# A change to a kernel

A Trainium2 kernel in raw Bass. Each change is traced through the code before it is run; then its result is given, and at the end why.

## The inputs

From the reference program:

~~~python
D_MODEL = 1024
BATCH = 1
SEQ = 256
DEPTH = 2
N_MEM = 256
EPS = 1e-6
ROPE_THETA = 10000.0
ATT_HEADS = 8
ATT_KV_HEADS = 2
ATT_HEAD_DIM = D_MODEL // ATT_HEADS
IDX_HEADS = 4
IDX_DIM = 64
TOPK_MAX = 256
Q_BLOCK = 128
GDN_HEADS = 8
GDN_DK = 128
GDN_DV = 128
CONV_K = 4
CHUNK = 64
XATT_HEADS = 4
XATT_HEAD_DIM = D_MODEL // XATT_HEADS
FF_DIM = -(-8 * D_MODEL // (3 * 256)) * 256
A_Q = ATT_HEADS * ATT_HEAD_DIM
A_KV = ATT_KV_HEADS * ATT_HEAD_DIM
I_Q = IDX_HEADS * IDX_DIM
I_K = IDX_DIM
I_W = IDX_HEADS
B_QK = GDN_HEADS * GDN_DK
B_V = GDN_HEADS * GDN_DV
B_QKV = 2 * B_QK + B_V
B_A = GDN_HEADS
B_B = GDN_HEADS
G_A = A_Q
G_B = B_V
IN_SPLITS = (A_Q, A_KV, A_KV, I_Q, I_K, I_W, B_QKV, B_A, B_B, G_A, G_B)
IN_COLS = A_Q + 2 * A_KV + I_Q + I_K + I_W + B_QKV + B_A + B_B + G_A + G_B
kernel_name = "hybrid_dsa_gdn_parallel_block"
_drawn_inputs = setup_inputs
def setup_inputs(seed: int = 0) -> dict:
    key = jax.random.key(seed)
    ks = jax.random.split(key, 24)
    f32 = jnp.float32
    def dense(k, shape, fan_in):
        return jax.random.normal(k, shape, f32) * (fan_in ** -0.5)
    def gain(k):
        return 1.0 + 0.02 * jax.random.normal(k, (DEPTH, D_MODEL), f32)
    x = jax.random.normal(ks[0], (BATCH, SEQ, D_MODEL), f32)
    mem = jax.random.normal(ks[1], (BATCH, N_MEM, D_MODEL), f32)
    offsets = jax.random.randint(ks[2], (BATCH, 1), 0, 1024, dtype=jnp.int32)
    positions = offsets + jnp.arange(SEQ, dtype=jnp.int32)[None, :]
    dt = jnp.exp(jax.random.uniform(ks[6], (DEPTH, GDN_HEADS), f32,
                                    jnp.log(0.001), jnp.log(0.1)))
    return {
        "x": x,
        "mem": mem,
        "positions": positions,
        "norm_mix_pre": gain(ks[3]),
        "w_in": dense(ks[4], (DEPTH, D_MODEL, IN_COLS), D_MODEL),
        "conv_w": 0.5 * jax.random.normal(ks[5], (DEPTH, CONV_K, B_QKV), f32),
        "a_log": jnp.log(jax.random.uniform(ks[7], (DEPTH, GDN_HEADS), f32, 1.0, 16.0)),
        "dt_bias": dt + jnp.log(-jnp.expm1(-dt)),
        "gdn_norm": 1.0 + 0.02 * jax.random.normal(ks[8], (DEPTH, GDN_DV), f32),
        "w_out": dense(ks[9], (DEPTH, A_Q, D_MODEL), A_Q),
        "norm_mix_post": gain(ks[10]),
        "norm_x_pre": gain(ks[11]),
        "norm_mem": gain(ks[12]),
        "w_xq": dense(ks[13], (DEPTH, D_MODEL, D_MODEL), D_MODEL),
        "w_xkv": dense(ks[14], (DEPTH, D_MODEL, 2 * D_MODEL), D_MODEL),
        "w_xo": dense(ks[15], (DEPTH, D_MODEL, D_MODEL), D_MODEL),
        "norm_x_post": gain(ks[16]),
        "norm_ffn_pre": gain(ks[17]),
        "w_gu": dense(ks[18], (DEPTH, D_MODEL, 2 * FF_DIM), D_MODEL),
        "w_down": dense(ks[19], (DEPTH, FF_DIM, D_MODEL), FF_DIM),
        "norm_ffn_post": gain(ks[20]),
    }
def setup_inputs(seed=0):
    import zlib
    import numpy as np
    out = dict(_drawn_inputs(seed))
    spreads = {}
    factors = {'norm_x_pre': 3.009, 'norm_x_post': 2.948, 'norm_ffn_post': 3.622}
    for name, (base, spread) in spreads.items():
        noise = np.random.default_rng([zlib.crc32(name.encode()), seed]).standard_normal(out[name].shape)
        drawn = base * np.exp(spread * noise) if base else spread * noise
        out[name] = __import__('jax').numpy.asarray(drawn.astype(out[name].dtype))
    for name, factor in factors.items():
        out[name] = (out[name] * factor).astype(out[name].dtype)
    return out
~~~

## The kernel

This version passes the check below. Parts that the changes do not touch are left out, as marked.

~~~python
from contextlib import ExitStack
import numpy as np
import concourse.bass as bass
from concourse import mybir
ALU = mybir.AluOpType
ACT = mybir.ActivationFunctionType
AX_X = mybir.AxisListType.X
F32 = mybir.dt.float32
F32R = mybir.dt.float32r
BF16 = mybir.dt.bfloat16
I32 = mybir.dt.int32
P = 128
D = 1024
KT = D // P
S = 256
TILES = S // P
DEPTH = 2
# ... lines 18 to 30 left out
SIZES = dict(q=HEADS * DH, k=KV_HEADS * DH, v=KV_HEADS * DH, iq=IDX_HEADS * IDX_DIM, ik=IDX_DIM, iw=IDX_HEADS,
             bq=D, bk=D, bv=D, ba=G_HEADS, bb=G_HEADS, ga=D, gb=D)
# ... lines 33 to 38 stand in the diff
    first, more = layer == 0, layer + 1 < DEPTH
    return (
# ... lines 41 to 43 left out
        + ([("xk", 2, 1)] if first else []) + both("xk", 3) + both("xv", 0) + [("xv", 1, 0)]
        + both("out", *range(4))
# ... lines 46 to 52 stand in the diff
FIRST_AT = [sum(key[0] < layer for key in ORDER) for layer in range(DEPTH + 1)]
RAWS, HIGHS = 5, 4
TOTAL = len(ORDER)
HALF_AT = {key: n for n, key in enumerate(ORDER)}
BLOCK = 32
# ... lines 58 to 62 left out
C_INV_I, C_SGN_A, C_SGN_I, C_ONE, C_EPS, C_NEGHALF = (C_INV_A + n for n in range(1, 7))
# ... lines 64 to 82 left out
        self.after = {}
        self.layer = 0
class Steps:
    def __init__(self, plan, sem, name):
        self.plan, self.sem, self.name, self.count = plan, sem, name, 0
    def mark(self, what):
        self.count += 1
        self.plan.marks[self.name, self.plan.layer, what] = self.count
        return 1
    def at(self, layer, what):
        return self.sem, self.plan.marks.get((self.name, layer, what), 1)
def program(nc, plan, x_in, mem_in, pos_in, weights, params, pre_gains, post_gains, consts, consts_b, m_dram, t_dram, out):
    with ExitStack() as ctx:
        top = [SBUF_START]
        def sb(name, cols, dt=F32, at=None, skip=0):
            start = top[0] if at is None else places[at.name] + 4 * skip
            t = nc.alloc_sbuf_tensor_at(f"sb_{name}", [P, cols], dt, offset=start, align_bytes=32)
            places[t.name] = start
            size = -(-cols * (2 if dt == BF16 else 4) // 32) * 32
            top[0] = max(top[0], start + size)
            assert top[0] <= SBUF_END, top[0]
            return t
        places = {}
        def steps(name):
            return Steps(plan, ctx.enter_context(nc.semaphore(name)), name)
        def sem(name):
            return ctx.enter_context(nc.semaphore(name))
        raw_t = sb("raw", RAWS * HALF)
        low_t = sb("low", RAWS * HALF, F32R, raw_t)
        high_t = sb("high", HIGHS * HALF, F32R)
# ... lines 113 to 115 left out
        vx_t = sb("vx", D * TILES)
# ... lines 117 to 123 left out
        y_t = sb("y", D * TILES)
        gates_t = sb("gates", 2 * D * TILES)
        conv_t = sb("conv", 3 * D * TILES)
        th_t = sb("th", 1024)
        sq_t = sb("sq", 1024)
        decay_t = sb("decay", 2048)
        attn_t = sb("attn", 2048)
        m_t = sb("m", 2048)
# ... lines 132 to 141 left out
        after_t = sb("after", P, F32R)
        g_round_t = sb("g_round", 16, F32R)
        g_high_t, g_low_t = sb("g_high", 2048, F32R, vx_t), sb("g_low", 2048, F32R, attn_t)
# ... lines 145 to 151 stand in the diff
        feat = lambda t: t[:, 0:D * TILES].rearrange("p (k t) -> p k t", t=S)
        mem_feat, kx, y = feat(mem_feat_t), feat(kx_t), feat(y_t)
        h = feat(h_high_t), feat(h_low_t)
# ... lines 155 to 161 stand in the diff
        after = const_t[:, C_AFTER:C_AFTER + P]
        upto = const_t[:, C_UPTO:C_UPTO + P]
        idx_bias = const_t[:, C_IDXBIAS:C_IDXBIAS + P]
        one = const_t[:, C_ONE:C_ONE + 1]
# ... lines 166 to 171 left out
        th = th_t[:, :].rearrange("p (b n) -> p b n", b=2)
        sq = sq_t[:, :].rearrange("p (b n) -> p b n", b=2)
# ... lines 174 to 185 left out
        ff_tok = ra_t[:, 0:512]
# ... lines 187 to 238 left out
        raw_loaded = [sem(f"raw_loaded_{k}") for k in range(RAWS)]
        high_ready = sem("high_ready")
        low_ready = [sem(f"low_ready_{k}") for k in range(RAWS)]
# ... lines 242 to 248 left out
        slots = steps("slots")
        mem_high_ready, mem_low_ready = sem("mem_high_ready"), sem("mem_low_ready")
        dve_part, act_part = steps("dve_part"), steps("act_part")
        pe_t = steps("pe_transposed")
# ... lines 253 to 256 left out
        pe_out = steps("pe_out_tile0")
# ... lines 258 to 263 left out
        act_ff = steps("act_ff")
        dve_norm = steps("dve_norm")
        dve_rope = steps("dve_rope")
        dve_gate = steps("dve_gate")
        dve_idx = steps("dve_idx")
        dve_conv = steps("dve_conv")
# ... lines 270 to 275 stand in the diff
        pool_gdn = steps("pool_gdn")
        pre_loaded = sem("pre_loaded")
# ... lines 278 to 282 left out
        def bank(what):
            return psum[:, plan.banks.get((plan.layer, what), 0), :]
# ... lines 285 to 292 left out
        def y_tile(c):
            return psum[:, 4 + 2 * c:6 + 2 * c, :].rearrange("p b n -> p (b n)")
        def cols(ap, n):
            m = ap.shape[-1]
# ... lines 297 to 315 stand in the diff
            if layer + 1 == DEPTH and part in ("gate", "up") and i == 0:
# ... lines 317 to 324 stand in the diff
        def pool_low(n):
            return not vector_low(n)
# ... lines 327 to 330 left out
        def ahead(what, extra):
            return plan.after.get((plan.layer, what), 0) + extra
# ... lines 333 to 354 left out
        def _(pe):
# ... lines 356 to 365 left out
            for layer in range(DEPTH):
# ... lines 367 to 370 left out
                def mark(done, what):
                    plan.after[layer, what] = used[0]
                    return done.mark(what)
                def claim(what, reader, banks=range(7), turns=True):
                    b = min(banks, key=lambda b: ((b - turn[0]) % 8))
                    if turns:
                        turn[0] = (b + 1) % 8
                    if b in last:
                        pe.wait_ge(*last[b][0].at(layer, last[b][1]))
                    last[b] = reader
                    plan.banks[layer, what] = b
                    return psum[:, b, :]
                def weights_here(n):
                    assert n == used[0]
                    used[0] = n + 1
                    pe.wait_ge(low_ready[n % RAWS], n // RAWS + 1)
                    return high[:, n % HIGHS, :], low[:, n % RAWS, :]
                def product(out, a, b, start, stop, **kw):
                    pe.matmul(out, a[0], b[0], start=start, stop=False, **kw)
                    pe.matmul(out, a[0], b[1], start=False, stop=False, **kw)
                    return pe.matmul(out, a[1], b[0], start=False, stop=stop, **kw)
                def pick(parts, f):
                    return f(parts[0]), f(parts[1])
                def wide_half(o, n, act, waits={}):
                    w = weights_here(n)
                    for k in range(KT):
                        if k in waits:
                            pe.wait_ge(*waits[k])
                        mm = product(o, pick(w, lambda t: t[:, k * P:(k + 1) * P]), pick(act, lambda t: t[:, k, :]), k == 0, k == KT - 1)
                    return mm
                def wide(key, act, reader, banks=range(7), waits={}):
                    o = claim(key, reader, banks)
                    for b in range(2):
                        mm = wide_half(o[:, b * S:(b + 1) * S], HALF_AT[(layer,) + key + (b,)], act, {} if b else waits)
                        mm.then_inc(slots.sem, mark(slots, key if b else (key, "first")))
                def keys_half(i, b, at):
                    o = claim(("xk", i, b), (act_copy, ("xk", i, b)), (at,))
                    wide_half(o[:, 0:S], HALF_AT[layer, "xk", i, b], mem_gain).then_inc(slots.sem, mark(slots, ("xk", i, b)))
# ... lines 409 to 420 left out
                        mm.then_inc(slots.sem, mark(slots, (part, i) if b else ((part, i), "first")))
# ... lines 422 to 432 left out
                                mm.then_inc(slots.sem, mark(slots, (part, i) if b else ((part, i), "first")))
# ... lines 434 to 447 left out
                                    mm.then_inc(slots.sem, mark(slots, (part, i) if b else ((part, i), "first")))
# ... lines 449 to 454 left out
                def norm_transposes(which, between=None):
                    for c in range(TILES):
                        if which == "ffn" and between is None:
                            keep_busy(WARM_NORM[c], 1)
                        for half in range(2):
# ... lines 460 to 463 left out
                            pe.wait_ge(*dve_norm.at(layer, ("xn", which, c, half)))
# ... lines 465 to 469 left out
                            tr.then_inc(pe_t.sem, mark(pe_t, what))
# ... lines 471 to 484 stand in the diff
                wide_half(o[:, 0:S], HALF_AT[layer, "small", 0, 0], h).then_inc(slots.sem, mark(slots, ("small", 0)))
                wide(("k", 0), h, (dve_rope, "k"))
# ... lines 487 to 490 left out
                tr.then_inc(pe_t.sem, mark(pe_t, "small_tok"))
# ... lines 492 to 853 left out
                if layer + 1 < DEPTH:
                    next_done, next_at = [0], [claim(("nk", 0), (act_copy, ("nk", 0)), (2,)), None]
                    def next_keys(n):
                        for s in range(next_done[0], next_done[0] + n):
# ... lines 858 to 864 left out
                            if k == KT - 1:
                                mm.then_inc(slots.sem, mark(slots, ("nk", 0) if half else (("nk", 0), "first")))
# ... lines 867 to 891 stand in the diff
                                mm.then_inc(pe_out.sem, mark(pe_out, ("down", c, half)))
                def first_slot():
                    gate_up = {}
                    w = {}
                    def turned(c):
                        for half in range(2):
                            pe.wait_ge(*dve_norm.at(layer, ("xn", "ffn", c, half)))
# ... lines 899 to 912 left out
                    def high_here(key, b):
                        n = HALF_AT[layer, key, 0, b]
                        pe.wait_ge(high_ready, n + 1)
# ... lines 916 to 923 stand in the diff
                        four("gate", 0, b, 0, 0)
                        weights_here(HALF_AT[layer, "gate", 0, b])
# ... lines 926 to 928 left out
                    for b in range(2):
                        pe.wait_ge(*dve_part.at(layer, ("h_low", "ffn", 0, b)))
# ... lines 931 to 943 left out
                        four("gate", 1, b, 1, 0).then_inc(slots.sem, mark(slots, ("gate", 0) if b else (("gate", 0), "first")))
                    weights_here(HALF_AT[layer, "up", 0, 1])
                    four("up", 0, 1, 0, 1)
                    for b in range(2):
                        four("up", 1, b, 0, 0)
                        four("up", 1, b, 0, 1)
                        four("up", 1, b, 1, 0).then_inc(slots.sem, mark(slots, ("up", 0) if b else (("up", 0), "first")))
# ... lines 951 to 963 stand in the diff
                    for half in range(2):
                        pe.wait_ge(*act_part.at(layer, ("h", "ffn", 1, half)))
                        for k in range(4 * half, 4 * half + 4):
                            pe.matmul(o[:, 0:S], w[0][:, k * P:(k + 1) * P], h[0][:, k, :], start=(k == 0), stop=False)
                    weights_here(n)
                    for k in range(KT):
                        pe.matmul(o[:, 0:S], w[1][:, k * P:(k + 1) * P], h[0][:, k, :], start=False, stop=False)
                    for half in range(2):
                        pe.wait_ge(*dve_part.at(layer, ("h_low", "ffn", 1, half)))
                        for k in range(4 * half, 4 * half + 4):
                            mm = pe.matmul(o[:, 0:S], w[0][:, k * P:(k + 1) * P], h[1][:, k, :], start=False, stop=(k == KT - 1))
# ... lines 975 to 996 stand in the diff
            act.dma_start(param_t[:, :], params[0]).then_inc(param_loaded, 16)
            for c in range(TILES):
                act.wait_ge(mem_loaded[c], 16)
                nc.scalar.activation(xn[:, c, :], mem_block(kx_t)[:, c, :], ACT.Square, scale=D ** -0.5, accum_out=ss[:, c:c + 1]).then_inc(mem_act, 1)
            act.dma_start(pre_gain_t[:, :], pre_gains[0:1, :].broadcast_to([P, D])).then_inc(pre_loaded, 16)
# ... lines 1002 to 1005 left out
            done = [0]
# ... lines 1007 to 1016 left out
            for layer in range(DEPTH):
                plan.layer = layer
                high_parts = lambda upto: highs(act, done, upto + HIGHS - 3)
# ... lines 1020 to 1077 left out
                def post_and_pre_norm(part, product, row, which):
                    start = 512
                    if product != "down":
                        half_squares(part, product)
# ... lines 1082 to 1093 stand in the diff
                        else:
                            act.wait_ge(*slots.at(layer, (product, LAST[product])))
# ... lines 1096 to 1190 left out
                        .then_inc(act_conv.sem, act_conv.mark(("tanh", j)))
# ... lines 1192 to 1196 left out
                        .then_inc(act_conv.sem, act_conv.mark(("sq", j)))
# ... lines 1198 to 1353 left out
                    norms_by_tile()
                act.wait_ge(*dve_part.at(layer, ("h_low", "ffn", 1, 1)))
# ... lines 1356 to 1377 stand in the diff
            act.wait_ge(gain_loaded, 16 * 3 * DEPTH)
        @block.gpsimd
        def _(pool):
# ... lines 1381 to 1386 left out
            done = [0]
# ... lines 1388 to 1390 left out
            for layer in range(DEPTH):
# ... lines 1392 to 1405 left out
                def postnorm(part, product, between=None):
                    if product != "down":
                        low_parts(ahead((product, 1), 2))
                        for c in range(TILES):
                            pool.wait_ge(*act_norm.at(layer, ("ss2a", part, c)))
                            nc.gpsimd.tensor_tensor(more[:, c:c + 1], ss2a[:, c:c + 1], eps_col, ALU.add)\
                                .then_inc(pool_norm.sem, pool_norm.mark(("half", part, c)))
                    for c in range(TILES):
# ... lines 1414 to 1420 stand in the diff
                        else:
                            low_parts(ahead(product, 1 if part == "x" else 2) - (HIGHS - 3 if between else 0))
                        pool.wait_ge(*pool_norm.at(layer, ("half", part, c)))
                        rsqrt(ss2[:, c:c + 1], rs2[:, c:c + 1], act_norm, ("ss2", part, c), ("post", part, c), more[:, c:c + 1])
                prenorm("mix")
                pool.wait_ge(*dve_norm.at(layer, ("xn", "mix", 1, 1)))
# ... lines 1427 to 1453 left out
                pool.wait_ge(*dve_norm.at(layer, ("xn", "ffn", 1, 1)))
# ... lines 1455 to 1460 stand in the diff
        def _(dve):
# ... lines 1462 to 1474 left out
            done = [0]
# ... lines 1476 to 1510 left out
            for layer in range(DEPTH):
                plan.layer = layer
                def link(ins, done, name):
                    ins.then_inc(done.sem, done.mark(name))
                    dve.wait_ge(*done.at(layer, name))
# ... lines 1516 to 1531 left out
                    norm_tile("ffn", 0)
# ... lines 1533 to 1553 left out
                def postnorm(part, product, row, final=False, between=None):
                    start = 512
                    def scale_first(c):
                        dve.wait_ge(*act_norm.at(layer, ("ss2a", part, c)))
                        V.tensor_tensor(y_tile(c)[:, 0:start], y_tile(c)[:, 0:start], gain_t[:, 0:start], ALU.mult)\
                            .then_inc(dve_norm.sem, dve_norm.mark(("scaled_a", part, c)))
                    if product != "down":
                        low_parts(ahead((product, 1), 4 if between else 2))
                        dve.wait_ge(gain_loaded, 16 * (3 * layer + row + 1))
                        for c in range(TILES):
# ... lines 1564 to 1574 stand in the diff
                        dve.wait_ge(*dve_norm.at(layer, ("scaled", part, c)))
                        dve.wait_ge(*pool_norm.at(layer, ("post", part, c)))
                        for half in range(2):
# ... lines 1578 to 1590 stand in the diff
                    tmp = rope_tmp[:, buf, 0:blocks * S].rearrange("p (b t) -> p b t", b=blocks)
                    low_parts(ahead(key, 2))
                    dve.wait_ge(*slots.at(layer, key))
# ... lines 1594 to 1631 left out
                link(V.tensor_tensor(ga_t, ga_t, ga_r, ALU.mult), dve_gate, "t2")
# ... lines 1633 to 1701 left out
                        .then_inc(dve_conv.sem, dve_conv.mark(("silu", j)))
# ... lines 1703 to 1909 left out
                else:
                    postnorm("x", "xo", 1, between=norms_by_tile)
                    h_low("ffn", 0)
                    low_parts(ahead("xo", 3))
# ... lines 1914 to 1937 stand in the diff
def mem_block(t):
    return t[:, :].rearrange("p (c d) -> p c d", c=TILES)
def flat(ap):
    return ap.rearrange("p a b -> p (a b)")
# ... lines 1942 to 1964 left out
    for layer in range(DEPTH):
        w_in = w["w_in"][layer]
        part = lambda name: w_in[:, COL[name]:COL[name] + SIZES[name]]
# ... lines 1968 to 1972 left out
        for n, (at, name, i, b) in enumerate(ORDER):
# ... lines 1974 to 1993 left out
    for layer in range(DEPTH):
# ... lines 1995 to 2003 left out
    for layer in range(DEPTH):
# ... lines 2005 to 2026 left out
~~~

## The check

Each version is built for the chip and then run in the instruction-level simulator with its race detector on. The run must end, and the outputs must be finite and agree with the reference within bounds. A version can fail by a data race, a semaphore race, a deadlock, NaN or inf, wrong values, a read of memory that it has not written, or a refusal by the build. The simulator fills memory that was never written with NaN and refuses most reads of bytes that still belong to an earlier tile.

## Change 1, to the kernel above

~~~diff
--- before.py
+++ after.py
@@ -33,6 +33,10 @@
 COL = dict(zip(SIZES, np.cumsum([0] + list(SIZES.values())[:-1]).tolist()))
 HALF = KT * P
 FF_SLOTS = FF // 256
+UNITS = FF_SLOTS - 1
+P_BANK = {1: 1, 6: 2, 7: 3, 2: 4, 3: 5, 4: 6, 5: 7}
+A11, A21, A12, A22, S1, S2, S3, S4 = range(8)
+T1, T3, T2, T4 = range(4)
 TOKENWISE = IDX_HEADS + 2 * G_HEADS
 both = lambda part, *which: [(part, i, b) for i in which for b in range(2)]
 def stream_of(layer):
@@ -46,7 +50,9 @@
         + [("xv", 1, 1)] + both("xv", 2) + [("xv", 3, 0), ("xv", 3, 1)]
         + both("xq", *range(4)) + both("xo", *range(4))
         + (both("nk", 0) if more else [])
-        + [step for i in range(FF_SLOTS) for step in both("gate", i) + both("up", i) + (both("down", i - 1) if i else [])]
+        + [step for i in range(FF_SLOTS) for step in (both("gate", i) + both("up", i) if i == 0 else
+                                                  [("gate", i, 0), ("up", i, 0)] + (both("down", i - 1) if i > 1 else [])
+                                                  + [("gate", i, 1), ("up", i, 1)] + (both("down", 0) if i == 1 else []))]
         + both("down", FF_SLOTS - 1)
     )
 ORDER = [(layer,) + key for layer in range(DEPTH) for key in stream_of(layer)]
@@ -145,7 +151,10 @@
         gain_t = sb("post_gain", D, F32, rc_t)
         y_high_t, y_low_t = sb("y_high", D * TILES, F32R, rb_t), sb("y_low", D * TILES, F32R, decay_t)
         ox_high_t, ox_low_t = sb("ox_high", D * TILES, F32R, attn_t), sb("ox_low", D * TILES, F32R, m_t)
-        ff_t = sb("ff", 2 * 3 * 512, F32R, gates_t)
+        ff_t = [sb(f"ff_{n}", 2 * D, F32R, t) for n, t in enumerate((gates_t, vx_t))]
+        ws_raw_t = [sb(f"ws_raw_{n}", 4 * 512, F32, t) for n, t in enumerate((conv_t, decay_t))]
+        ws_low_t = [sb(f"ws_low_{n}", 4 * 512, F32R, t) for n, t in enumerate((conv_t, decay_t))]
+        ws_high_t = [sb("ws_high_0", 4 * 512, F32R, conv_t, 4 * 512), sb("ws_high_1", 4 * 512, F32R, attn_t)]
         psum = ctx.enter_context(nc.psum_tensor("psum", [P, 8, 512], F32))
         raw, high, low = (t[:, :].rearrange("p (r n) -> p r n", n=HALF) for t in (raw_t, high_t, low_t))
         x = x_t[:, :].rearrange("p (c d) -> p c d", c=TILES)
@@ -155,7 +164,11 @@
         mem_gain = feat(mem_high_t), feat(mem_low_t)
         y_parts = feat(y_high_t), feat(y_low_t)
         ox = feat(ox_high_t), feat(ox_low_t)
-        ff = tuple(ff_t[:, n:n + 3 * 512].rearrange("p (r k t) -> p r k t", r=3, k=2) for n in (0, 3 * 512))
+        ff = [tuple(t[:, n:n + D].rearrange("p (m t) -> p m t", t=P) for n in (0, D)) for t in ff_t]
+        ff_all = y_t[:, 0:D].rearrange("p (m t) -> p m t", t=P)
+        ws_raw, ws_high, ws_low = ([t[:, :].rearrange("p (m n) -> p m n", n=512) for t in both_sets] for both_sets in (ws_raw_t, ws_high_t, ws_low_t))
+        s1, u2, u3, u4 = (m_t[:, 512 * n:512 * n + 512] for n in range(4))
+        c22 = y_t[:, 1024:1536]
         vx = vx_t[:, :].rearrange("p (c d) -> p c d", c=TILES)
         rope = rope_t[:, :].rearrange("p (w t) -> p w t", w=4)
         ident = const_t[:, C_IDENT:C_IDENT + P]
@@ -270,6 +283,7 @@
         dve_att = steps("dve_att")
         dve_gdn = steps("dve_gdn")
         dve_ff = steps("dve_ff")
+        act_t, dve_t, pool_t, pe_down = steps("act_t"), steps("dve_t"), steps("pool_t"), steps("pe_down")
         pool_norm = steps("pool_norm")
         x_ready = sem("x_ready")
         table = sem("table")
@@ -297,19 +311,24 @@
             return ap.unsqueeze(2).broadcast_to([P, m, n])
         def heads(ap, m):
             return ap.unsqueeze(1).broadcast_to([P, m, ap.shape[-1]])
+        def width(n):
+            return HALF // 2 if ORDER[n][1] == "down" and ORDER[n][2] < UNITS and ORDER[n][3] == 0 else HALF
+        def pair_half(part, i, b):
+            at = 0 if part == "gate" else S
+            return psum[:, 3 if (i, b) == (1, 1) else 0, at:at + S]
         def highs(act, done, upto):
             for n in range(done[0], min(upto, TOTAL)):
                 act.wait_ge(raw_loaded[n % RAWS], 16 * (n // RAWS + 1))
                 if n >= HIGHS:
                     act.wait_ge(slots.sem, n - HIGHS + 1)
-                nc.scalar.activation(high[:, n % HIGHS, :], raw[:, n % RAWS, :], ACT.Copy).then_inc(high_ready, 1)
+                nc.scalar.activation(high[:, n % HIGHS, 0:width(n)], raw[:, n % RAWS, 0:width(n)], ACT.Copy).then_inc(high_ready, 1)
                 done[0] = n + 1
         def lows(eng, done, upto, mine):
             for n in range(done[0], min(upto, TOTAL)):
                 k = n % RAWS
                 if mine(n):
                     eng.wait_ge(high_ready, n + 1)
-                    eng.tensor_tensor(low[:, k, :], raw[:, k, :], high[:, n % HIGHS, :].bitcast(F32), ALU.subtract).then_inc(low_ready[k], 1)
+                    eng.tensor_tensor(low[:, k, 0:width(n)], raw[:, k, 0:width(n)], high[:, n % HIGHS, 0:width(n)].bitcast(F32), ALU.subtract).then_inc(low_ready[k], 1)
                 done[0] = n + 1
         def vector_low(n):
             layer, part, i, b = ORDER[n]
@@ -317,8 +336,10 @@
                 return True
             if part == "gate" and i == 0:
                 return b == 0
-            if part in ("gate", "up", "down") and i not in (3, 4, 5):
+            if part == "up" and i == 0:
                 return n % 2 == 1
+            if part == "down":
+                return True
             if layer > 0 and (part, i, b) in (("xk", 1, 1), ("xk", 2, 0), ("xk", 2, 1)):
                 return True
             return n in (0, 2, 3) or (part, i, b) in (("xv", 2, 0), ("xv", 2, 1), ("xv", 3, 0), ("xo", 3, 1), ("nk", 0, 1))
@@ -471,14 +492,18 @@
                 for i in range(2 if layer == 0 else 0):
                     wide(("xk", i), mem_gain, (act_copy, ("xk", i)), range(4), {} if i else {k: (mem_low_ready, KT * layer + k + 1) for k in range(KT)})
                 if layer > 0:
-                    keys_half(1, 0, 0)
-                    keys_half(1, 1, 1)
-                    keys_half(2, 0, 2)
+                    pe.wait_ge(*act_ff.at(layer - 1, "s1"))
+                    keys_half(1, 0, 1)
+                    pe.wait_ge(*dve_ff.at(layer - 1, "u2"))
+                    keys_half(1, 1, 2)
+                    pe.wait_ge(*dve_ff.at(layer - 1, "u3"))
+                    keys_half(2, 0, 3)
                 norm_transposes("mix")
                 if layer == 0:
                     keys_half(2, 0, 2)
                 else:
-                    keys_half(2, 1, 3)
+                    pe.wait_ge(*dve_ff.at(layer - 1, ("c", 1, 1)))
+                    keys_half(2, 1, 0)
                 pe.wait_ge(*dve_part.at(layer, ("h_low", "mix", 1, 0)))
                 wide(("iq", 0), h, (dve_rope, "iq"), (4,), waits={4: dve_part.at(layer, ("h_low", "mix", 1, 1))})
                 o = claim(("small", 0), (dve_rope, "ik"), (5,))
@@ -867,25 +892,46 @@
                         next_done[0] += n
                     norm_transposes("ffn", lambda c, half: next_keys(((12, 0), (2, 1))[c][half]))
                     next_keys(1)
-                def down(i):
+                def feature_block(part, i, b):
+                    if part == "gate":
+                        if (i, b) == (1, 0):
+                            claim("pairs", (dve_ff, ("ff", UNITS, 1)), (0,), False)
+                        elif (i, b) == (1, 1):
+                            claim("pair beside", (dve_ff, ("ff", 1, 1)), (3,), False)
+                        else:
+                            pe.wait_ge(*dve_ff.at(layer, ("ff", i, 0) if b else ("ff", i - 1, 0 if i == 2 else 1)))
+                    wide_half(pair_half(part, i, b), HALF_AT[layer, part, i, b], h).then_inc(slots.sem, mark(slots, (part, i, b)))
+                def times(i, p, a, w, n):
+                    return product(psum[:, P_BANK[p], :], pick(ff[i % 2], lambda t: t[:, a, :]), pick(w, lambda t: t[:, n * 512:(n + 1) * 512]),
+                                   i == 0, i == UNITS - 1 and p in (1, 5, 6, 7))
+                def down_rows(i):
+                    if i == 0:
+                        for p, b in P_BANK.items():
+                            claim(("p", p), (dve_norm, ("x", "ffn", 1, 1)), (b,), False)
                     pe.wait_ge(*dve_part.at(layer, ("ff_low", i)))
-                    for k in range(2):
-                        w = weights_here(HALF_AT[layer, "down", i, k])
-                        for c in range(TILES):
-                            for half in range(2):
-                                mm = product(down_banks[half][c], pick(ff, lambda t: t[:, i % 3, k, c * P:(c + 1) * P]),
-                                             pick(w, lambda t: t[:, half * 512:(half + 1) * 512]), i == 0 and k == 0, False)
-                        mm.then_inc(slots.sem, mark(slots, ("down", i) if k else (("down", i), "first")))
+                    w = weights_here(HALF_AT[layer, "down", i, 0])
+                    times(i, 1, A11, w, 0).then_inc(slots.sem, mark(slots, (("down", i), "first")))
+                    w = weights_here(HALF_AT[layer, "down", i, 1])
+                    times(i, 2, A12, w, 0)
+                    times(i, 3, S4, w, 1).then_inc(slots.sem, mark(slots, ("down", i)))
+                def down_sums(i):
+                    t = ws_high_t[i % 2][:, :], ws_low_t[i % 2][:, :]
+                    pe.wait_ge(*pool_t.at(layer, ("low", i)))
+                    times(i, 5, S1, t, T1)
+                    times(i, 7, S3, t, T3)
+                    pe.wait_ge(*dve_t.at(layer, ("low", i)))
+                    times(i, 6, S2, t, T2).then_inc(pe_down.sem, mark(pe_down, ("p6", i)))
+                    times(i, 4, A22, t, T4).then_inc(pe_down.sem, mark(pe_down, ("sums", i)))
                 def down_end(i):
                     pe.wait_ge(*dve_part.at(layer, ("ff_low", i)))
-                    w = []
+                    w = [weights_here(HALF_AT[layer, "down", i, k]) for k in range(2)]
+                    claim(("p", 0), (dve_ff, ("c", 1, 1)), (0,), False)
                     for c in range(TILES):
                         for half in range(2):
+                            b = 0 if (c, half) == (1, 1) else 4 + 2 * c + half
                             for k in range(2):
-                                if c == 0 and half == 0:
-                                    w.append(weights_here(HALF_AT[layer, "down", i, k]))
-                                mm = product(down_banks[half][c], pick(ff, lambda t: t[:, i % 3, k, c * P:(c + 1) * P]),
-                                             pick(w[k], lambda t: t[:, half * 512:(half + 1) * 512]), False, k == 1)
+                                mm = product(psum[:, b, :], pick(ff[i % 2], lambda t: t[:, 2 * k + c, :]),
+                                             pick(w[k], lambda t: t[:, half * 512:(half + 1) * 512]), b == 0 and k == 0, k == 1)
                                 if c == 1 and half == 1:
                                     mm.then_inc(slots.sem, mark(slots, ("down", i) if k else (("down", i), "first")))
                             if (c, half) != (1, 1):
@@ -916,8 +962,8 @@
                         w[key, b] = high[:, n % HIGHS, :], low[:, n % RAWS, :]
                     turned(0)
                     keep_busy(2, 1)
-                    gate_up["gate"] = claim(("gate", 0), (dve_ff, ("silu", 0)), range(4))
-                    gate_up["up"] = claim(("up", 0), (dve_ff, ("ff", 0)), range(4))
+                    gate_up["gate"] = claim(("gate", 0), (dve_ff, ("silu", 0)), (3,))
+                    gate_up["up"] = claim(("up", 0), (dve_ff, ("ff", 0)), (2,))
                     for b in range(2):
                         high_here("gate", b)
                         pe.wait_ge(*act_part.at(layer, ("h", "ffn", 0, b)))
@@ -951,13 +997,13 @@
                 def ff_transposes():
                     what = ("ff_t", 0)
                     pe.wait_ge(*dve_ff.at(layer, ("ff", 0)))
-                    o = claim(what, (dve_part, ("ff_low", 0)), range(4))
+                    o = claim(what, (dve_ff, ("ff_copied", 0)), (1,))
                     for k in range(2):
                         for c in range(TILES):
                             tr = pe.transpose(o[:, k * S + c * P:k * S + (c + 1) * P], ff_tok[:, c * 256 + k * P:c * 256 + (k + 1) * P], ident)
                     tr.then_inc(pe_t.sem, mark(pe_t, what))
                 def first_gate():
-                    o = claim(("gate", 0), (dve_ff, ("silu", 0)), range(4))
+                    o = claim(("gate", 0), (dve_ff, ("silu", 0)), (3,))
                     n = HALF_AT[layer, "gate", 0, 0]
                     pe.wait_ge(high_ready, n + 1)
                     w = high[:, n % HIGHS, :], low[:, n % RAWS, :]
@@ -975,22 +1021,24 @@
                     mm.then_inc(slots.sem, mark(slots, (("gate", 0), "first")))
                     wide_half(o[:, S:2 * S], HALF_AT[layer, "gate", 0, 1], h).then_inc(slots.sem, mark(slots, ("gate", 0)))
                 by_tile = layer + 1 == DEPTH
-                for i in range(FF_SLOTS):
-                    if i == 0 and by_tile:
-                        first_slot()
-                    elif i == 0:
-                        first_gate()
-                    else:
-                        wide(("gate", i), h, (dve_ff, ("silu", i)), (2,) if i == 1 and by_tile else range(4))
-                    if i == 1 and by_tile:
+                if by_tile:
+                    first_slot()
+                else:
+                    first_gate()
+                    wide(("up", 0), h, (dve_ff, ("ff", 0)), (1,))
+                for i in range(1, FF_SLOTS):
+                    feature_block("gate", i, 0)
+                    if by_tile and i == 1:
                         ff_transposes()
-                    if i > 0 or not by_tile:
-                        wide(("up", i), h, (dve_part, ("ff_low", i)), range(4))
-                    if i == 0:
-                        down_banks = y_banks("down")
-                    else:
-                        down(i - 1)
-                down_end(FF_SLOTS - 1)
+                    feature_block("up", i, 0)
+                    if i > 1:
+                        down_rows(i - 1)
+                    feature_block("gate", i, 1)
+                    feature_block("up", i, 1)
+                    if i == 1:
+                        down_rows(0)
+                    down_sums(i - 1)
+                down_end(UNITS)
         @block.scalar
         def _(act):
             act.dma_start(const_t[:, 0:N_FIRST], consts[:, 0:N_FIRST]).then_inc(consts_loaded, 16)
@@ -1082,12 +1130,12 @@
                     for c in range(TILES):
                         if product == "down":
                             if c == 0:
-                                high_parts(ahead((product, 0, 0), 1))
-                            act.wait_ge(*pe_out.at(layer, (product, c, 0)))
+                                high_parts(ahead((product, UNITS), 1))
+                            act.wait_ge(*dve_ff.at(layer, ("c", c, 0)))
                             nc.scalar.activation(junk(c)[:, 0:512], y_tile(c)[:, 0:512], ACT.Square, scale=D ** -0.5, accum_out=ss2a[:, c:c + 1])\
                                 .then_inc(act_norm.sem, act_norm.mark(("ss2a", part, c)))
-                        if product == "down" and c == 0:
-                            act.wait_ge(*pe_out.at(layer, (product, 0, 1)))
+                        if product == "down":
+                            act.wait_ge(*dve_ff.at(layer, ("c", c, 1)))
                         elif c == 0:
                             high_parts(ahead(product, 1 if part == "x" else 2))
                             act.wait_ge(*pe_out.at(layer, product))
@@ -1356,22 +1404,45 @@
                 if layer + 1 < DEPTH:
                     load_pre_gain(3)
                     copy(flat(kx[:, 0:2, :]), bank(("nk", 0)), slots, ("nk", 0), act_copy, ("nk", 0))
-                for i in range(FF_SLOTS):
-                    high_parts(ahead(("gate", i), 1 if i == 0 and layer + 1 == DEPTH else 3))
-                    act.wait_ge(*slots.at(layer, ("gate", i)))
+                high_parts(ahead(("gate", 0), 1 if layer + 1 == DEPTH else 3))
+                act.wait_ge(*slots.at(layer, ("gate", 0)))
+                nc.scalar.activation(th[:, 0, :], bank(("gate", 0)), ACT.Tanh, scale=0.5).then_inc(act_ff.sem, act_ff.mark(("tanh", 0)))
+                high_parts(ahead(("up", 0), 3))
+                def ff_high(i):
+                    blocks_here = 8 if i < UNITS else 4
                     if i >= 2:
-                        act.wait_ge(*dve_ff.at(layer, ("silu", i - 2)))
-                    nc.scalar.activation(th[:, i % 2, :], bank(("gate", i)), ACT.Tanh, scale=0.5).then_inc(act_ff.sem, act_ff.mark(("tanh", i)))
-                    high_parts(ahead(("up", i), 3))
-                    if i >= 3:
-                        act.wait_ge(*slots.at(layer, ("down", i - 3)))
-                    turned = i == 0 and layer + 1 == DEPTH
-                    if turned:
-                        act.wait_ge(*pe_t.at(layer, ("ff_t", 0)))
-                    else:
-                        act.wait_ge(*dve_ff.at(layer, ("ff", i)))
-                    nc.scalar.activation(ff[0][:, i % 3, :, :].rearrange("p k t -> p (k t)"), bank(("ff_t", 0) if turned else ("up", i)), ACT.Copy)\
-                        .then_inc(act_part.sem, act_part.mark(("ff", i)))
+                        act.wait_ge(*pe_down.at(layer, ("sums", i - 2)))
+                        act.wait_ge(*slots.at(layer, ("down", i - 2)))
+                    act.wait_ge(*dve_ff.at(layer, ("sums", i) if i < UNITS else ("ff", i, 1)))
+                    nc.scalar.activation(ff[i % 2][0][:, 0:blocks_here, :], ff_all[:, 0:blocks_here, :], ACT.Copy).then_inc(act_part.sem, act_part.mark(("ff", i)))
+                def tanh(i, b):
+                    act.wait_ge(*slots.at(layer, ("up", i, b)))
+                    act.wait_ge(*dve_ff.at(layer, ("silu", i - 1, b) if i > 1 else ("silu", 0)))
+                    nc.scalar.activation(th[:, b, 0:S], pair_half("gate", i, b), ACT.Tanh, scale=0.5).then_inc(act_ff.sem, act_ff.mark(("tanh", i, b)))
+                def sums_high(i):
+                    for n, name in ((0, "first"), (2, "second")):
+                        act.wait_ge(*dve_t.at(layer, (name, i)))
+                        nc.scalar.activation(ws_high[i % 2][:, n:n + 2, :], ws_raw[i % 2][:, n:n + 2, :], ACT.Copy).then_inc(act_t.sem, act_t.mark((name, i)))
+                ff_high(0)
+                highs(act, done, HALF_AT[layer, "down", 0, 1] + 1)
+                sums_high(0)
+                for i in range(1, FF_SLOTS):
+                    base = HALF_AT[layer, "gate", i, 0]
+                    highs(act, done, base + 5)
+                    tanh(i, 0)
+                    highs(act, done, base + 6)
+                    if i == 1:
+                        tanh(1, 1)
+                    highs(act, done, base + 8)
+                    highs(act, done, base + 9)
+                    if i > 1:
+                        tanh(i, 1)
+                    highs(act, done, base + 10)
+                    ff_high(i)
+                    if i < UNITS:
+                        sums_high(i)
+                act.wait_ge(*slots.at(layer, (("down", UNITS - 1), "first")))
+                nc.scalar.activation(s1, psum[:, P_BANK[1], :], ACT.Copy).then_inc(act_ff.sem, act_ff.mark("s1"))
                 post_and_pre_norm("ffn", "down", None, None)
             act.wait_ge(param_loaded, 16 * DEPTH)
             act.wait_ge(pre_loaded, 16 * 3 * DEPTH)
@@ -1414,7 +1485,7 @@
                         if between and c == 1:
                             between()
                         if product == "down":
-                            low_parts(ahead((product, 0, 0), 2))
+                            low_parts(ahead((product, UNITS), 2))
                             pool.wait_ge(*act_norm.at(layer, ("ss2a", part, c)))
                             nc.gpsimd.tensor_tensor(more[:, c:c + 1], ss2a[:, c:c + 1], eps_col, ALU.add)\
                                 .then_inc(pool_norm.sem, pool_norm.mark(("half", part, c)))
@@ -1455,6 +1526,14 @@
                 if layer + 1 < DEPTH:
                     gate0 = HALF_AT[layer, "gate", 0, 0]
                     pool.wait_ge(low_ready[gate0 % RAWS], gate0 // RAWS + 1)
+                for i in range(1, FF_SLOTS):
+                    lows(nc.gpsimd, done, HALF_AT[layer, "up", i, 0] + 1, pool_low)
+                    pool.wait_ge(*act_t.at(layer, ("first", i - 1)))
+                    pool.wait_ge(*dve_t.at(layer, ("t2", i - 1)))
+                    n = (i - 1) % 2
+                    nc.gpsimd.tensor_tensor(ws_low[n][:, 0:2, :], ws_raw[n][:, 0:2, :], ws_high[n][:, 0:2, :].bitcast(F32), ALU.subtract)\
+                        .then_inc(pool_t.sem, pool_t.mark(("low", i - 1)))
+                    lows(nc.gpsimd, done, HALF_AT[layer, "up", i, 1] + 1, pool_low)
                 postnorm("ffn", "down")
                 low_parts(FIRST_AT[layer + 1] + 2)
         @block.vector
@@ -1564,11 +1643,15 @@
                             scale_first(c)
                         low_parts(ahead(product, 0 if between else 2))
                     else:
-                        low_parts(ahead((product, 0, 0), 2))
                         dve.wait_ge(gain_loaded, 16 * (3 * layer + row + 1))
                     for c in range(TILES):
                         if product == "down":
+                            if c == 0:
+                                between(0, 0)
+                                between(0, 1)
                             scale_first(c)
+                            if c == 0:
+                                between(1, 0)
                         dve.wait_ge(*act_norm.at(layer, ("ss2", part, c)))
                         V.tensor_tensor(y_tile(c)[:, start:D], y_tile(c)[:, start:D], gain_t[:, start:D], ALU.mult)\
                             .then_inc(dve_norm.sem, dve_norm.mark(("scaled", part, c)))
@@ -1578,13 +1661,15 @@
                             to = slice(512 * half, 512 * half + 512)
                             ins = V.scalar_tensor_tensor(out=x[:, c, to], in0=y_tile(c)[:, to], scalar=rs2[:, c:c + 1], in1=x[:, c, to],
                                                          op0=ALU.mult, op1=ALU.add)
+                            if product == "down" and (c, half) == (0, 0):
+                                between(1, 1)
                             if final:
                                 ins.then_inc(x_ready, 1)
                             else:
                                 ins.then_inc(dve_norm.sem, dve_norm.mark(("x", part, c, half)))
                         if part == "mix":
                             low_parts(ahead((product, LAST[product]), 3 + c))
-                        if between and c == 0:
+                        if between and c == 0 and product != "down":
                             between()
                 def rotate(what, key, out, blocks, cos, half, name, buf):
                     src = bank(key)[:, 0:blocks * S].rearrange("p (b t) -> p b t", b=blocks)
@@ -1914,24 +1999,93 @@
                     norm_tile("ffn", 1)
                     low_parts(ahead("xo", 4))
                     h_low("ffn", 1)
-                for i in range(FF_SLOTS):
-                    turned = i == 0 and layer + 1 == DEPTH
-                    low_parts(ahead(("gate", i), 0 if turned else 3))
-                    dve.wait_ge(*act_ff.at(layer, ("tanh", i)))
-                    link(V.scalar_tensor_tensor(out=sq[:, i % 2, :], in0=th[:, i % 2, :], scalar=1.0, in1=bank(("gate", i)),
-                                                op0=ALU.add, op1=ALU.mult), dve_ff, ("silu", i))
-                    low_parts(ahead(("up", i), 2))
-                    dve.wait_ge(*slots.at(layer, ("up", i)))
-                    V.scalar_tensor_tensor(out=ff_tok if turned else bank(("up", i)), in0=sq[:, i % 2, :], scalar=0.5, in1=bank(("up", i)),
-                                           op0=ALU.mult, op1=ALU.mult).then_inc(dve_ff.sem, dve_ff.mark(("ff", i)))
-                    if turned:
-                        low_parts(ahead(("up", 0), 4))
-                    low_parts(ahead(("up", i), 3))
+                turned = layer + 1 == DEPTH
+                low_parts(ahead(("gate", 0), 0 if turned else 3))
+                dve.wait_ge(*act_ff.at(layer, ("tanh", 0)))
+                link(V.scalar_tensor_tensor(out=sq[:, 0, :], in0=th[:, 0, :], scalar=1.0, in1=bank(("gate", 0)),
+                                            op0=ALU.add, op1=ALU.mult), dve_ff, ("silu", 0))
+                low_parts(ahead(("up", 0), 2))
+                dve.wait_ge(*slots.at(layer, ("up", 0)))
+                link(V.scalar_tensor_tensor(out=ff_tok if turned else flat(ff_all[:, 0:4, :]), in0=sq[:, 0, :], scalar=0.5, in1=bank(("up", 0)),
+                                            op0=ALU.mult, op1=ALU.mult), dve_ff, ("ff", 0))
+                if turned:
+                    low_parts(ahead(("up", 0), 4))
+                    dve.wait_ge(*pe_t.at(layer, ("ff_t", 0)))
+                    link(V.tensor_copy(flat(ff_all[:, 0:4, :]), bank(("ff_t", 0))), dve_ff, ("ff_copied", 0))
+                def row_sums(i):
+                    def one(out, a, b, op, name):
+                        return link(V.tensor_tensor(ff_all[:, out, :], ff_all[:, a, :], ff_all[:, b, :], op), dve_ff, (name, i))
+                    one(S1, A21, A22, ALU.add, "s1")
+                    one(S2, S1, A11, ALU.subtract, "s2")
+                    one(S3, A11, A21, ALU.subtract, "s3")
+                    one(S4, A12, S2, ALU.subtract, "sums")
+                def ff_low(i):
+                    blocks_here = 8 if i < UNITS else 4
                     dve.wait_ge(*act_part.at(layer, ("ff", i)))
-                    V.tensor_tensor(ff[1][:, i % 3, :, :].rearrange("p k t -> p (k t)"), bank(("ff_t", 0) if turned else ("up", i)),
-                                    ff[0][:, i % 3, :, :].rearrange("p k t -> p (k t)").bitcast(F32), ALU.subtract)\
+                    V.tensor_tensor(ff[i % 2][1][:, 0:blocks_here, :], ff_all[:, 0:blocks_here, :], ff[i % 2][0][:, 0:blocks_here, :].bitcast(F32), ALU.subtract)\
                         .then_inc(dve_part.sem, dve_part.mark(("ff_low", i)))
-                postnorm("ffn", "down", 2, final=True)
+                def weight_row(i, k):
+                    n = HALF_AT[layer, "down", i, k]
+                    dve.wait_ge(raw_loaded[n % RAWS], 16 * (n // RAWS + 1))
+                    return raw[:, n % RAWS, 0:512], raw[:, n % RAWS, 512:1024]
+                def first_sum(i):
+                    if i > 1:
+                        dve.wait_ge(*pe_down.at(layer, ("sums", i - 2)))
+                    b11, b12 = weight_row(i, 0)
+                    V.tensor_tensor(ws_raw[i % 2][:, T1, :], b12, b11, ALU.subtract).then_inc(dve_t.sem, dve_t.mark(("t1", i)))
+                def other_sums(i):
+                    t = ws_raw[i % 2]
+                    b11, b12 = weight_row(i, 0)
+                    b21, b22 = weight_row(i, 1)
+                    link(V.tensor_tensor(t[:, T3, :], b22, b12, ALU.subtract), dve_t, ("first", i))
+                    link(V.tensor_tensor(t[:, T2, :], t[:, T3, :], b11, ALU.add), dve_t, ("t2", i))
+                    link(V.tensor_tensor(t[:, T4, :], b21, t[:, T2, :], ALU.subtract), dve_t, ("second", i))
+                def sums_low(i):
+                    dve.wait_ge(*act_t.at(layer, ("second", i)))
+                    n = i % 2
+                    V.tensor_tensor(ws_low[n][:, 2:4, :], ws_raw[n][:, 2:4, :], ws_high[n][:, 2:4, :].bitcast(F32), ALU.subtract).then_inc(dve_t.sem, dve_t.mark(("low", i)))
+                def silu(i, b):
+                    dve.wait_ge(*act_ff.at(layer, ("tanh", i, b)))
+                    link(V.scalar_tensor_tensor(out=sq[:, b, 0:S], in0=th[:, b, 0:S], scalar=1.0, in1=pair_half("gate", i, b),
+                                                op0=ALU.add, op1=ALU.mult), dve_ff, ("silu", i, b))
+                def gated(i, b):
+                    dve.wait_ge(*slots.at(layer, ("up", i, b)))
+                    link(V.scalar_tensor_tensor(out=flat(ff_all[:, 2 * b:2 * b + 2, :]), in0=sq[:, b, 0:S], scalar=0.5, in1=pair_half("up", i, b),
+                                                op0=ALU.mult, op1=ALU.mult), dve_ff, ("ff", i, b))
+                row_sums(0)
+                first_sum(0)
+                other_sums(0)
+                ff_low(0)
+                for i in range(1, FF_SLOTS):
+                    lows(V, done, HALF_AT[layer, "down", i - 1, 1] + 1, vector_low)
+                    silu(i, 0)
+                    gated(i, 0)
+                    sums_low(i - 1)
+                    if i < UNITS:
+                        first_sum(i)
+                    else:
+                        lows(V, done, HALF_AT[layer, "down", UNITS, 1] + 1, vector_low)
+                    silu(i, 1)
+                    gated(i, 1)
+                    if i < UNITS:
+                        row_sums(i)
+                        other_sums(i)
+                    ff_low(i)
+                def add(out, a, b, name):
+                    link(V.tensor_tensor(out, a, b, ALU.add), dve_ff, name)
+                p_of = lambda p: psum[:, P_BANK[p], :]
+                dve.wait_ge(*act_ff.at(layer, "s1"))
+                dve.wait_ge(*pe_down.at(layer, ("p6", UNITS - 1)))
+                add(u2, p_of(6), s1, "u2")
+                add(u3, p_of(7), u2, "u3")
+                add(u4, p_of(5), u2, "u4")
+                add(c22, p_of(5), u3, "c22")
+                def whole(c, half):
+                    dve.wait_ge(*(slots.at(layer, ("down", UNITS)) if (c, half) == (1, 1) else pe_out.at(layer, ("down", c, half))))
+                    out = y_tile(c)[:, half * 512:(half + 1) * 512]
+                    V.tensor_tensor(out, psum[:, 0, :] if (c, half) == (1, 1) else out, ((s1, u4), (u3, c22))[c][half], ALU.add)\
+                        .then_inc(dve_ff.sem, dve_ff.mark(("c", c, half)))
+                postnorm("ffn", "down", 2, final=True, between=whole)
                 low_parts(FIRST_AT[layer + 1] + 3)
 CONV_SLOTS = [(part, i) for part in ("bk", "bq", "bv") for i in range(4)]
 LAST = {"out": 3, "xo": 3, "down": FF_SLOTS - 1}
~~~

### Trace

1. Hunks in order.
- Constants: FF = 2816, so FF_SLOTS = 11, UNITS = 10; bank map P_BANK; block indices.
- Stream: the halves of slots 1 to 10 are reordered.
- Aliases: `ff_t` on gates/vx, `ws_raw`/`ws_low` on conv/decay, `ws_high` on conv+2048 and attn; views `s1,u2,u3,u4` on `m_t`, `ff_all` and `c22` on `y_t`.
- Semaphores `act_t, dve_t, pool_t, pe_down`.
- `width`, `pair_half`, `vector_low`.
- PE: next-layer key banks 1, 2, 3, 0; feature blocks; seven products; `down_end`.
- ACT, Pool and DVE: new slot loops, and a tail that combines the products.

2. Is the algebra right? Index 2k+c gives A11, A21, A12, A22 at 0..3, and `gated` writes `2*b:2*b+2`, which agrees. S1=A21+A22, S2=S1-A11, S3=A11-A21, S4=A12-S2. T1=B12-B11, T3=B22-B12, T2=T3+B11, T4=B21-T2 (sign flipped). Then C11=P1+P2, U2=P1+P6, U3=U2+P7, U4=U2+P5, C12=U4+P3, C21=U3+P4 because of the flip, C22=U3+P5. The code adds s1 to bank 4 (P2), u4 to bank 5 (P3), u3 to bank 6 (P4), and c22 to bank 0. All four match. Slot 10 goes plainly onto 4, 5, 6 and bank 0.

3. Do start flags destroy a sum? Each P owns a whole bank, with `i == 0` on its first matmul. Bank 0 is shared by gate (0:256) and up (256:512). The Trainium skill says that a first matmul clears the bits of the whole bank but not the data; gate's group is finished when up starts, so its values survive. `b == 0 and k == 0` starts bank 0 afresh in `down_end`.

4. `low_t` lies on `raw_t`, so lows destroy raw weights. Can T sums read the ruins? All down halves are `vector_low`, so DVE does both. `other_sums(i)` precedes `lows(V, done, HALF_AT[layer, "down", i - 1, 1] + 1, ...)` of the next trip, and its links cover the earlier T1 read. Half (i,0) is lowered only over 512 columns, and PE uses only column block 0 of it. Half (i,1) is full width, with `times(2,...,0)` and `times(3,...,1)`. Slot 10 is full width because `width` asks `< UNITS`.

5. Deadlock, first trip. Let g be gate(1,0): g..g+5 are gate10, up10, gate11, up11, down00, down01. A high n needs slots >= n-3. Before the loop ACT goes to g+5, needing g+2, so up10 done. Pool lowers g and g+1 before its first new wait. Gate11 and up11 lows follow `act_t first(0)` and `dve_t t2(0)`, which need PE's progress only as far as up10. PE then reaches up11, ACT runs tanh(1,1), DVE reaches ff(1,1), and the bank 3 claim for P7 in `down_rows(0)` passes. ACT's highs through g+9 need slots g+6, which is down01 done; that needs DVE's lows at the trip's start and no later ACT work. No cycle.

6. Middle trip, base = gate(i,0): +2, +3 down(i-1), +4, +5 gate/up(i,1), +8, +9 down(i). ACT through +4 needs base+1; through +7 needs base+4 (down(i-1,1) used). Those down halves were made high in the former trip, and DVE lowers them at the top of this one. Through +8 needs gate(i,1), which waits on `("ff", i, 0)`, served by tanh(i,0) earlier on ACT. Then tanh(i,1), +9 (base+6), ff_high. The raw-loading gate is not printed; with five slots it should ask no more than these.

7. Last trip: +6, +7 are down(10), lowered by DVE before silu(10,1); their highs need base+4, available. +8 and +9 belong to the next layer, or are cut by `min(upto, TOTAL)`. `down_end` needs ff_low(10), whose ACT producer does not wait on it. Closed.

8. Weight-sum buffers. Does anything overwrite set n while PE reads it? `first_sum(i)` waits `pe_down ("sums", i - 2)`, which is on P4, the last of the four products, and matmuls complete in program order. ACT's `ws_high` writes follow `first(i)`, hence the same wait. Pool writes T1, T3 in place only after ACT `first` and DVE `t2`, the last reader of T3. DVE writes T2, T4 after ACT `second`, itself after linked T4. Ordered.

9. `ff` sets: `ff_high(i)` waits both `sums(i-2)` and `down(i-2)`, covering S1..S3, A22 and A11, A12, S4. `ff_all` is overwritten by gated(i,0) after ff_low(i-1), which waited for ACT's copy. `th` is guarded by silu(i-1,b).

10. Bank conflicts. In bank 0, tanh waits until up(i,b) is written, silu waits for tanh, gated for up, and PE's next gate waits for ff: (2,0) waits ff(1,0), since (1,1) sat in bank 3. ACT's s1 reads bank 1 after the last P1 mark; nothing else uses bank 1 then. u2 waits `p6` of slot 9, and P5, P7 precede P6 on PE. `whole(1,1)` writes bank 7 only after u4 and c22, both linked. Each DVE sum has at most one PSUM input, which the Trainium skill demands.

11. Tail ordering. ACT's half squares wait c(0,0), c(0,1), c(1,0), c(1,1). DVE issues c(1,0) before waiting for ss2(0), and c(1,1) after x(0,0), which needs only tile 0's statistics. Pool's rsqrt for tile 0 needs nothing from tile 1. No cycle.

12. `claim(("p", p), (dve_norm, ("x", "ffn", 1, 1)), ...)` names a mark that `final=True` never makes, so `at` would give 1. Does a claim rely on it? Within the layer nothing claims banks 1-7 after `down_rows(0)`. In the next layer the keys wait explicitly for s1, u2, u3 and c(1,1), the last readers of banks 1, 2, 3, 0. Where `last` is reset is not printed. Banks 4, 5 become free with x(0,*), and "xn mix" for tile 0 comes later on DVE; tile 1 frees 6, 7 likewise. The transposes' bank choice is in left-out lines, but the most natural rotations fall on freed banks.

13. Aliases: first writes to gates, vx, conv, decay, attn, m come after `ff(0)`, which depends on h from x after "xo"; the visible earlier users (ox, y_low, vx among them) are consumed by then. Where `junk(c)` lives, and whether it touches `m_t` or `y_t` during the tail, is not printed. The gain load's trigger is not printed either. Sizes fit: 2048 columns in decay and attn, 4096 of conv's 6144; no growth of the top.

14. The riskiest new access is DVE's read of raw weights sharing bytes with the lows, closed by DVE doing the lows one trip later, behind the links of `other_sums`. No fault was found in the printed lines; left-out aliases and triggers leave some doubt. The forecast is that the version passes.

Verdict before the run: it passes the check (chance of passing: 79 in 100).

### Result

The version passed the check. It also gave the right result on a Trainium2 chip.

## Why change 1 passed

A near version failed with a data race:

~~~text
RaceCondition: Single-core race (core 0)
WRITE(sb_ws_low_0_94) without proper synchronization with prior op READ(sb_ws_raw_0_92) which is DVE instruction #488, but this WRITE is only synchronized with DVE instructions through #487.
Prior Instruction I-13142 : DVE TensorTensor wait:S[dve_t]>=2 out=[dt.float32@sb_ws_raw_0_92_set+1024:[[2048, 128], [1, 512]]] in=[dt.float32@sb_ws_raw_0_92_set+512:[[2048, 128], [1, 512]], dt.float32@sb_raw_49_set:[[5120, 128], [1, 512]]] op=AluOpType.add  update:S[dve_t]++1
[cut]
~~~

From that version to this one:

~~~diff
--- before.py
+++ after.py
@@ -1530,4 +1530,5 @@
                     lows(nc.gpsimd, done, HALF_AT[layer, "up", i, 0] + 1, pool_low)
                     pool.wait_ge(*act_t.at(layer, ("first", i - 1)))
+                    pool.wait_ge(*dve_t.at(layer, ("t2", i - 1)))
                     n = (i - 1) % 2
                     nc.gpsimd.tensor_tensor(ws_low[n][:, 0:2, :], ws_raw[n][:, 0:2, :], ws_high[n][:, 0:2, :].bitcast(F32), ALU.subtract)\
~~~

The tightest place is Pool's in-place split of T1 and T3. `ws_low_t` has the same start as `ws_raw_t` in both sets, so `ws_low[n][:, 0:2, :]` overwrites both sums.

DVE's last reader of T3 is `V.tensor_tensor(t[:, T2, :], t[:, T3, :], b11, ALU.add)`. ACT's `first` copy waits only for DVE's T3 mark, `("first", i)`. Waiting for ACT therefore orders Pool after DVE's writing of T3, not after DVE's reading of it. `pool.wait_ge(*dve_t.at(layer, ("t2", i - 1)))` supplies the missing order; T4 afterwards reads T2, not T3.

The near version lacks exactly that line. Its message names the prior op: a DVE add with output at +1024 (T2) and inputs at +512 (T3) and in the raw ring, waiting for `dve_t` at 2. The marks run t1 = 1, first = 2, t2 = 3. The unordered op is a write of `sb_ws_low_0`, synchronised through DVE #487 but not #488: Pool's subtraction, the only write through `ws_low` that covers T3 and the one that the differing line guards.

The deciding rule comes from the code and the message: an in-place write must wait for every reader on another engine, and a wait reaching an earlier instruction of that engine does not cover the later one.

The trace in hindsight. Step 8 decided it: "Pool writes T1, T3 in place only after ACT `first` and DVE `t2`, the last reader of T3". That is the near version's pair. Step 14 ranked the raw/low ring as riskier; that access is closed as well, by the lows coming a trip later, behind the waits in the links of `other_sums`.

Steps 6, 12 and 13 rested partly on left-out lines: the raw loads, where `last` is reset and the transposes' banks, and the places of `junk(c)` and the gain load. The simulator pass settles those doubts for its race and deadlock checks. The right result on the chip is reported separately.

To carry over. When one engine overwrites a buffer in place through an alias, list every other engine's reads of those bytes, including reads issued after the mark that the writer's wait chain reaches, and for each of those engines find a wait covering its last.
